# A change to a kernel

A Trainium2 kernel in raw Bass. Each change is traced through the code before it is run; then its result is given, and at the end why.

## The inputs

From the reference program:

~~~python
D_MODEL = 2048
BATCH = 1
SEQ = 256
DEPTH = 2
MIX_WIDTH = D_MODEL
MLSTM_WIDTH = MIX_WIDTH // 2
MLSTM_HEADS = 4
MLSTM_DV = MLSTM_WIDTH // MLSTM_HEADS
MLSTM_DK = MLSTM_DV // 2
MLSTM_CHUNK = 64
POOL_WIDTH = MIX_WIDTH - MLSTM_WIDTH
POOL_WINDOWS = (2, 4, 8, 16)
POOL_GROUP = POOL_WIDTH // len(POOL_WINDOWS)
EVEN_SIZES = (MLSTM_HEADS * MLSTM_DK, MLSTM_HEADS * MLSTM_DK, MLSTM_WIDTH, MLSTM_WIDTH, MLSTM_HEADS, MLSTM_HEADS, POOL_WIDTH)
EVEN_IN = sum(EVEN_SIZES)
GLA_HEADS = 4
GLA_DK_TOTAL = D_MODEL // 2
GLA_DV_TOTAL = D_MODEL
GLA_DK = GLA_DK_TOTAL // GLA_HEADS
GLA_DV = GLA_DV_TOTAL // GLA_HEADS
GLA_GATE_RANK = 16
GLA_TAU = 16.0
GLA_CHUNK = 32
ODD_SIZES = (GLA_DK_TOTAL, GLA_DK_TOTAL, GLA_DV_TOTAL, GLA_DV_TOTAL, GLA_GATE_RANK)
ODD_IN = sum(ODD_SIZES)
PEER_KEYS = 128
PEER_EXPERTS = PEER_KEYS * PEER_KEYS
PEER_HEADS = 8
PEER_QDIM = 256
PEER_HALF = PEER_QDIM // 2
PEER_TOPK = 16
PEER_BLOCK = 128
N_EVEN = (DEPTH + 1) // 2
N_ODD = DEPTH // 2
def setup_inputs(seed: int = 0) -> dict:
    key = jax.random.key(seed)
    ks = jax.random.split(key, 21)
    f32 = jnp.float32
    def nrm(k, shape, std):
        return jax.random.normal(k, shape, f32) * std
    def gain(k, shape):
        return 1.0 + 0.02 * jax.random.normal(k, shape, f32)
    return {
        'x': jax.random.normal(ks[0], (BATCH, SEQ, D_MODEL), f32),
        'e_norm': gain(ks[1], (N_EVEN, D_MODEL)),
        'e_w_in': nrm(ks[2], (N_EVEN, D_MODEL, EVEN_IN), D_MODEL ** -0.5),
        'e_b_igate': nrm(ks[3], (N_EVEN, MLSTM_HEADS), 0.1),
        'e_b_fgate': 3.0 + nrm(ks[4], (N_EVEN, MLSTM_HEADS), 0.5),
        'e_head_gain': gain(ks[5], (N_EVEN, MLSTM_WIDTH)),
        'e_w_pool': nrm(ks[6], (N_EVEN, len(POOL_WINDOWS), POOL_GROUP, POOL_GROUP), POOL_GROUP ** -0.5),
        'e_pool_scale': gain(ks[7], (N_EVEN, POOL_WIDTH)),
        'e_w_out': nrm(ks[8], (N_EVEN, MIX_WIDTH, D_MODEL), MIX_WIDTH ** -0.5),
        'o_norm': gain(ks[9], (N_ODD, D_MODEL)),
        'o_w_in': nrm(ks[10], (N_ODD, D_MODEL, ODD_IN), D_MODEL ** -0.5),
        'o_w_gate': nrm(ks[11], (N_ODD, GLA_GATE_RANK, GLA_DK_TOTAL), GLA_GATE_RANK ** -0.5),
        'o_b_gate': nrm(ks[12], (N_ODD, GLA_DK_TOTAL), 0.1),
        'o_head_gain': gain(ks[13], (N_ODD, GLA_DV_TOTAL)),
        'o_w_out': nrm(ks[14], (N_ODD, GLA_DV_TOTAL, D_MODEL), GLA_DV_TOTAL ** -0.5),
        'f_norm': gain(ks[15], (DEPTH, D_MODEL)),
        'f_w_q': nrm(ks[16], (DEPTH, D_MODEL, PEER_HEADS * PEER_QDIM), D_MODEL ** -0.5),
        'f_sub_keys': nrm(ks[17], (DEPTH, PEER_HEADS, 2, PEER_KEYS, PEER_HALF), PEER_HALF ** -0.5),
        'f_u': nrm(ks[18], (DEPTH, PEER_EXPERTS, D_MODEL), D_MODEL ** -0.5),
        'f_v': nrm(ks[19], (DEPTH, PEER_EXPERTS, D_MODEL), PEER_HEADS ** -0.5),
        'final_norm': gain(ks[20], (D_MODEL,)),
    }
def setup_inputs(seed=0):
    import zlib
    import numpy as np
    out = dict(_drawn_inputs(seed))
    spreads = {}
    factors = {'e_b_igate': 200.0, 'o_head_gain': 28.488, 'final_norm': 23.652}
    for name, (base, spread) in spreads.items():
        noise = np.random.default_rng([zlib.crc32(name.encode()), seed]).standard_normal(out[name].shape)
        drawn = base * np.exp(spread * noise) if base else spread * noise
        out[name] = jnp.asarray(drawn.astype(out[name].dtype))
    for name, factor in factors.items():
        out[name] = (out[name] * factor).astype(out[name].dtype)
    return out
~~~

## The kernel

This version passes the check below. Parts that the changes do not touch are left out, as marked.

~~~python
from contextlib import ExitStack
import concourse.bass as bass
import numpy as np
from concourse import mybir
F32 = mybir.dt.float32
F32R = mybir.dt.float32r
BF16 = mybir.dt.bfloat16
U32 = mybir.dt.uint32
ALU = mybir.AluOpType
ACT = mybir.ActivationFunctionType
AX = mybir.AxisListType
P = 128
D = 2048
T = 256
TB = T // P
KB = D // P
# ... lines 17 to 23 left out
G_TAU = 16.0
G_SUB = 16
N_KEYS = 128
# ... lines 27 to 43 stand in the diff
          ("qk", 1, 32), ("r", 1, 32), ("v", 1, 32), ("out", 1, 32), ("wq", 1, 32),
          ("u", 1, 256), ("vt", 1, 256)]
SLAB0, _n = {}, 0
for _name, _layer, _k in PHASES:
    SLAB0[_name, _layer] = _n
    _n += _k
# ... lines 50 to 56 stand in the diff
E_Q, E_K, E_V, E_SO = 8192, 9216, 10240, 12288
E_PAD, E_PW = 16, 16 + T
E_PT, E_S2, E_S4 = 14336, 16512, 18688
# ... lines 60 to 66 left out
def decoder_kernel(nc, x_in, dense0, dense1, u0, u1, v_tab, keys, gains, last_gain, gates_in, w_pool, inv_count,
                   w_glow, w_gate, out):
    ctx = ExitStack()
    with ctx:
        def sb(name, shape, dt=F32):
            return ctx.enter_context(nc.sbuf_tensor(name, shape, dt))
        def S(name):
            return ctx.enter_context(nc.semaphore(name))
        spill = nc.dram_tensor("x_spill", (P, TB * D), F32).ap()
        big = sb("big", [P, 32768])
        act_hi_t = sb("act_hi_t", [P, KB, T], F32R)
        act_lo_t = sb("act_lo_t", [P, KB, T], F32R)
# ... lines 79 to 81 left out
        w_hi = sb("w_hi", [P, RING, SLAB], F32R)
# ... lines 83 to 85 left out
        iota = sb("iota", [P, TOPK])
        iota2 = sb("iota2", [P, P, 2], BF16)
        ident = sb("ident", [P, P])
        zrow = sb("zrow", [1, P])
        epst = sb("epst", [P, 1])
        credit = sb("credit", [1, 2])
        tri01 = sb("tri01", [P, T])
# ... lines 93 to 107 stand in the diff
        ps = ctx.enter_context(nc.psum_tensor("ps", [P, 8, 512], F32))
        s_x = [S(f"s_x{c}") for c in range(4)]
        s_landed = [S(f"s_landed{s}") for s in range(RING)]
# ... lines 111 to 117 left out
        s_lo = S("s_lo")
        s_used = S("s_used")
        s_evac = S("s_evac")
# ... lines 121 to 136 left out
        s_tk = S("s_tk")
# ... lines 138 to 175 left out
        s_sc = S("s_sc")
        s_cvs = S("s_cvs")
        s_cexp = S("s_cexp")
        s_slots = S("s_slots")
        s_jt_ps = S("s_jt_ps")
        s_jt = S("s_jt")
        s_key1 = S("s_key1")
# ... lines 183 to 188 stand in the diff
        def at(o, n, k=None):
            a = big[:, o:o + n]
            return a if k is None else a.rearrange("p (k t) -> p k t", k=k)
        def pool_bank(j):
            return ps[:, (5, 6, 7, 2)[j // 2], T * (j % 2):T * (j % 2) + T]
# ... lines 194 to 201 left out
            return at(O_V + 1024 * (g % KE_BUFS), 1024, 8)
        G_PER = P // G_SUB
        def exp_count(g):
# ... lines 205 to 212 stand in the diff
        def banks(b, nb):
            return ps[:, b:b + nb, :].rearrange("p b n -> p (b n)")
        G_NORM = [0, 16, 32, 48]
# ... lines 216 to 237 left out
        def _(sp):
            for c in range(4):
                sp.dma_start(at(XT + 1024 * c, 1024), x_in[:, c // 2, 1024 * (c % 2):1024 * (c % 2 + 1)]).then_inc(s_x[c], 16)
            sp.dma_start(gain[:, :], gains).then_inc(s_gain, 16)
            def load(slot, n, src, wait=True):
                if wait:
                    sp.wait_ge(s_used, n - (RING - 1))
                sp.dma_start(w_raw[:, slot, :], src).then_inc(s_landed[slot], 16)
            for layer, (dense, u) in enumerate(((dense0, u0), (dense1, u1))):
                n0 = SLAB0["qk", layer]
                if layer == 0:
                    for s in range(RING):
                        load(s, s, dense[s], wait=False)
                with sp.Fori(1 if layer == 0 else 0, DENSE[layer] // RING) as i:
                    for s in range(RING):
                        load(s, i * RING + (n0 + s), dense[bass.ds(i * RING + s, 1)].rearrange("a p n -> (a p) n"))
                n0 = SLAB0["u", layer]
                with sp.Fori(0, 2 * N_KEYS // RING) as i:
                    for s in range(RING):
# ... lines 257 to 271 stand in the diff
                        sp.wait_ge(s_fin_act, c + 1)
                    else:
                        sp.wait_ge(s_fin, 4 * tb + c + 1 - 2 * tb)
                    sp.dma_start(out[:, tb, 512 * c:512 * (c + 1)], at(F_OUT + D * tb + 512 * c, 512)).then_inc(s_out, 16)
            sp.wait_ge(s_out, 128)
        @block.gpsimd
        def _(pool):
# ... lines 279 to 291 left out
            pool.dma_start(wg[:, :, 0:4], gates_in[:, 0:KB, 0:4]).then_inc(s_consts, 16)
# ... lines 293 to 344 left out
            def exponents():
# ... lines 346 to 349 left out
                pool.tensor_tensor(at(O_QE, 2048).rearrange("p (g t) -> p g t", t=G_SUB), b3,
                                   b3[:, :, mid:mid + 1].broadcast_to([P, 128, G_SUB]), ALU.subtract).then_inc(s_karg, 1)
                for g in range(T // G_SUB):
                    s0, n = g // G_PER * P, G_SUB * (g % G_PER + 1)
                    ref = G_SUB * g + mid
                    if g == 2:
                        for o, t in ((O_QX, P), (O_KX, 0)):
                            pool.tensor_tensor(at(o, 1024, 8), b8[:, :, t:t + P],
                                               b8[:, :, P - 1:P].broadcast_to([P, 8, P]), ALU.subtract).then_inc(s_karg, 1)
                    if g >= KE_BUFS:
                        pool.wait_ge(s_att_ps, att_count(g - KE_BUFS))
                    pool.tensor_tensor(ke_buf(g)[:, :, 0:n], b8[:, :, s0:s0 + n],
                                       b8[:, :, ref:ref + 1].broadcast_to([P, 8, n]), ALU.subtract).then_inc(s_karg, 1)
            for layer in range(2):
                if layer == 1:
                    whole(FILL["h", 1])
                    exponents()
                pool.wait_ge(s_xadd, rows_added(2 * layer + 1, 8))
                for c in range(PIECES):
# ... lines 369 to 379 stand in the diff
                    pool.dma_start(at(O_WGL, 256), w_glow).then_inc(s_consts, 16)
                    pool.dma_start(big[0:G_RANK, O_WGATE:O_WGATE + 1024], w_gate).then_inc(s_consts, 16)
                    pool.dma_start(at(K_KEYS, 2048), keys[1]).then_inc(s_keys, 16)
        @block.scalar
        def _(act):
# ... lines 385 to 390 left out
            def hi(slot, n):
                act.wait_ge(s_landed[slot], (n // RING + 1) * 16 if isinstance(n, int) else (n - slot) * 4 + 16)
                act.activation(w_hi[:, slot, :], w_raw[:, slot, :], ACT.Copy).then_inc(s_hi, 1)
# ... lines 394 to 397 left out
            def ahead(n0):
                hi(0, n0)
                hi(1, n0 + 1)
                flush()
                hi(2, n0 + 2)
                hi(3, n0 + 3)
            def stream(name, layer, nblocks, evac, after=None):
                n0 = SLAB0[name, layer]
                evac(0)
                if after:
                    after(-1)
                def turn(i):
                    hi(0, i * 4 + n0)
                    hi(1, i * 4 + (n0 + 1))
                    evac(i * 2 - 1)
                    if after:
                        after(i * 2 - 2)
                    hi(2, i * 4 + (n0 + 2))
                    hi(3, i * 4 + (n0 + 3))
                    evac(i * 2)
                    if after:
                        after(i * 2 - 1)
                with act.Fori(1, nblocks // 2) as i:
                    turn(i)
                def last():
                    evac(nblocks - 1)
                    if after:
                        after(nblocks - 2)
                        after(nblocks - 1)
                pending[0] = last
            def block_to(name, layer, o, func=ACT.Copy, width=T, skip=0, scale=1.0, hi_part=None):
                n0 = SLAB0[name, layer]
                turnwise = [0]
                def evac(b):
                    if isinstance(b, int):
                        par = b % 2
                        dst = at(o + skip + b * width, T)
                    else:
                        par = 1 - turnwise[0] % 2
                        turnwise[0] += 1
                        dst = big[:, bass.ds(b * width + (o + skip), T)]
# ... lines 439 to 637 left out
            def experts(layer):
                norm(2 * layer + 1, SLAB0["wq", layer])
                qbase = SLAB0["wq", layer]
                sc = at(K_SC, 4096).rearrange("p (b h c n) -> p b h c n", b=TB, h=HEADS, c=2)
                q_turn = [0]
                def q_evac(b):
                    if isinstance(b, int):
                        par = b % 2
                    else:
                        par = 1 - q_turn[0] % 2
# ... lines 648 to 653 left out
                def sc_save(q):
                    if isinstance(q, int):
                        if q < 0:
                            return
                        par, head = q % 2, q // 2
                        act.wait_ge(s_sc_ps, 16 * layer + q + 2)
                        act.activation(sc[:, :, head, par, :], bank(2 + par, T, TB), ACT.Copy).then_inc(s_sc, 1)
                    else:
                        par = s_turn[0] % 2
# ... lines 663 to 665 left out
                        dst = src.rearrange("p (a n) -> p a n", n=P)[:, 0:17:16, :]
                        act.activation(dst, bank(2 + par, T, TB), ACT.Copy).then_inc(s_sc, 1)
                stream("wq", layer, 16, q_evac, after=sc_save)
                ahead(SLAB0["u", layer])
                ubase = SLAB0["u", layer]
                def ge(b, par, first=False):
                    act.wait_ge(s_used, b * 2 + (ubase + 2))
                    dst = at(b * T, T) if isinstance(b, int) else big[:, bass.ds(b * T, T)]
                    act.activation(dst, bank(par, T), ACT.Gelu).then_inc(s_evac, 1)
                act.wait_ge(s_spill, 16 * PIECES * (layer + 1))
                ge(0, 0)
                for s in range(4):
                    hi(s, ubase + 4 + s)
                    if s % 2:
                        ge(s // 2 + 1, (s // 2 + 1) % 2)
                def u_turn(i):
                    for s in range(8):
# ... lines 683 to 721 stand in the diff
            experts(1)
            deviations(4)
            act.wait_ge(s_diag, TB * 4 + 2)
# ... lines 725 to 729 left out
        def _(dve):
# ... lines 731 to 735 left out
            def lo(slot, n):
                dve.wait_ge(s_hi, n + 1)
                dve.tensor_tensor(w_lo[:, slot, :], w_raw[:, slot, :], w_hi[:, slot, :].bitcast(F32),
                                  ALU.subtract).then_inc(s_lo, 1)
            def ahead(n0):
                for s in range(RING):
                    lo(s, n0 + s)
            def stream(name, layer, nslabs):
                n0 = SLAB0[name, layer]
                with dve.Fori(1, nslabs // RING) as i:
                    for s in range(RING):
                        lo(s, i * RING + (n0 + s))
# ... lines 748 to 988 left out
            tk_count = [0]
# ... lines 990 to 993 left out
            def topk_steps(i):
# ... lines 995 to 1022 left out
                if isinstance(i, int):
                    de, dc = e12[:, :, i, :], cv[:, i, :]
                else:
                    de = e12[:, :, bass.ds(i, 1), :].rearrange("p c a k -> p c (a k)")
                    dc = cv[:, bass.ds(i, 1), :].rearrange("p a k -> p (a k)")
                yield lambda: tk_chain(dve.tensor_reduce(de, pick.rearrange("p (c k j) -> p c k j", c=2, j=TOPK), AX.X, ALU.add))
# ... lines 1029 to 1064 stand in the diff
                pairs = rstd[:, :].rearrange("p (t x) -> p t x", x=2)
                for c in range(WPARTS):
# ... lines 1067 to 1159 stand in the diff
                    tb, c = BY_BANK[n]
                    if c < 2:
                        dve.wait_ge(s_used, vbase + 2 * N_KEYS - RING)
                    elif n < 7:
                        dve.wait_ge(s_ypart, 4 * layer + 1 + (n - 4) + 1)
                    else:
                        dve.wait_ge(s_used, vbase + 2 * N_KEYS)
# ... lines 1167 to 1170 left out
                if layer == 1:
                    dve.wait_ge(s_last_gain, 16)
                    dve.wait_ge(s_xadd, rows_added(k, 4))
                    for c in range(2):
                        dve.tensor_tensor(at(F_SCALED + 512 * c, 512), xs(1, c), at(F_GAIN + 512 * c, 512),
                                          ALU.mult).then_inc(s_scaled, 1)
# ... lines 1177 to 1202 left out
        def _(pe):
# ... lines 1204 to 1207 left out
            def half_block(slot, n, b, half, fill=None):
                pe.wait_ge(s_lo, n + 1)
                for k in range(8):
                    kb = 8 * half + k
                    if fill is not None:
                        pe.wait_ge(s_alo, KB * fill + max(kb, 3) + 1)
                    c = slice(P * k, P * (k + 1))
                    ins = three(ps[:, b, 0:T], w_hi[:, slot, c], w_lo[:, slot, c], act_hi_t[:, kb, :],
                                act_lo_t[:, kb, :], start=kb == 0, stop=kb == KB - 1)
                ins.then_inc(s_used, 1)
# ... lines 1218 to 1240 left out
            def v_groups(layer, ngroups):
                n0 = SLAB0["v", layer]
                for g in range(ngroups):
                    if g >= 2:
                        pe.wait_ge(s_vevac, 4 * layer + 2 * (g - 1))
                    for q in range(8):
# ... lines 1247 to 1257 left out
                        ins.then_inc(s_used, 1)
            def turn(k):
                for tb in range(TB):
                    pe.wait_ge(s_diag, TB * k + tb + 1)
# ... lines 1262 to 1264 left out
            def out_gemm(layer, beside):
                n0 = SLAB0["out", layer]
                def piece(g, q, tb):
                    for k in range(2):
                        kb = 2 * q + k
                        if g == 0 and tb == 0:
                            pe.wait_ge(s_alo, KB * FILL["y", layer] + kb + 1)
                        c = slice(512 * k, 512 * (k + 1))
                        t = slice(P * tb, P * (tb + 1))
                        o = bank(OUT_BANKS[layer][g % 2][tb])
                        pe.matmul(o, act_lo_t[:, kb, t], w_hi[:, q % 4, c], start=kb == 0, stop=False)
                        pe.matmul(o, act_hi_t[:, kb, t], w_lo[:, q % 4, c], start=False, stop=False)
                        ins = pe.matmul(o, act_hi_t[:, kb, t], w_hi[:, q % 4, c], start=False, stop=kb == KB - 1)
                    return ins
# ... lines 1279 to 1295 stand in the diff
                turn(0)
                gemm("qk", 0, 8, fill=FILL["h", 0])
                pe.wait_ge(s_pool, POOL_CONSTS)
# ... lines 1299 to 1307 left out
                def scores(h):
                    if h == 0:
                        pe.wait_ge(s_rows, 1)
                        pe.wait_ge(s_vevac, 4)
                        pe.wait_ge(s_evac, BLOCK0["p", 0])
# ... lines 1313 to 1325 left out
                def outputs(h):
# ... lines 1327 to 1332 left out
                    for vt in range(2):
                        v = [at(E_V + 1024 * sb_ + 256 * h + P * vt, P) for sb_ in range(2)]
                        pe.matmul(ps[:, 7, T * vt:T * vt + T], v[0], w[:, 0:T], start=True, stop=True)
                        pe.matmul(ps[:, 7, T * vt + P:T * vt + T], v[1], w[:, T:384], start=False, stop=False,
                                  skip_group_check=True)
# ... lines 1338 to 1357 left out
                def blocks(name, beside):
# ... lines 1359 to 1371 left out
            def odd():
# ... lines 1373 to 1426 left out
                def o_head(h):
# ... lines 1428 to 1431 left out
                    for vt in range(4):
# ... lines 1433 to 1436 left out
                        ins = pe.matmul(ps[:, b, o + P:o + T], v[1], w[1][:, P:T], start=False, stop=False,
                                        skip_group_check=True)
# ... lines 1439 to 1448 left out
                v0 = SLAB0["v", 1]
# ... lines 1450 to 1470 left out
            def experts(layer):
                pe.wait_ge(s_keys, 16 * (layer + 1))
                def key_scores(q, par=None):
                    par = q % 2 if par is None else par
                    pe.wait_ge(s_evac, q + (BLOCK0["wq", layer] + 1))
                    if not (isinstance(q, int) and q < 2):
                        pe.wait_ge(s_sc, q + 16 * layer)
# ... lines 1478 to 1483 left out
                ub, u0_ = BLOCK0["u", layer], SLAB0["u", layer]
                def u_turn(i, after=None):
                    for b in range(4):
                        pe.wait_ge(s_evac, i * 4 + (ub + b - 1))
                        for half in range(2):
                            s = 2 * b + half
# ... lines 1490 to 1495 stand in the diff
                    pe.wait_ge(s_slots, layer + 1)
                    for c in range(2):
                        for tb in range(TB):
                            pe.transpose(ps[:, 3, T * c + P * tb:T * c + P * (tb + 1)],
                                         e12[:, c, HEADS * tb:HEADS * (tb + 1), :].rearrange("p h k -> p (h k)"),
                                         ident[:, :])
                    for tb in range(TB):
                        ins = pe.transpose(ps[:, 4, P * tb:P * (tb + 1)],
# ... lines 1504 to 1572 stand in the diff
                            ins.then_inc(s_ypart, 1)
                if layer == 0:
# ... lines 1575 to 1581 left out
def lay_out(x, e_norm, e_w_in, e_b_igate, e_b_fgate, e_head_gain, e_w_pool, e_pool_scale, e_w_out,
            o_norm, o_w_in, o_w_gate, o_b_gate, o_head_gain, o_w_out,
            f_norm, f_w_q, f_sub_keys, f_u, f_v, final_norm):
    def blocks(w):
# ... lines 1586 to 1630 left out
~~~

## The check

Each version is built for the chip and then run in the instruction-level simulator with its race detector on. The run must end, and the outputs must be finite and agree with the reference within bounds. A version can fail by a data race, a semaphore race, a deadlock, NaN or inf, wrong values, a read of memory that it has not written, or a refusal by the build. The simulator fills memory that was never written with NaN and refuses most reads of bytes that still belong to an earlier tile.

## Change 1, to the kernel above

~~~diff
--- before.py
+++ after.py
@@ -27,17 +27,17 @@
 HEADS = 8
 TOPK = 16
 ITEMS = TB * HEADS
-PARTS = 2
-HALF = N_KEYS // PARTS
-SC_TOKENS = 32
+DIRECT = N_KEYS // 2
+SC_TOKENS = 16
 SC_TURNS = T // SC_TOKENS
 WPARTS = 3
 PIECES = 8
 PIECE = KB * T // PIECES
-SC_FIRST = HALF // 4 + 1
-COEFFS = 2 * HALF + (N_KEYS - HALF)
+SC_FIRST = DIRECT // 4
+V_TURN = 8
 SLAB = 1024
 RING = 4
+HELD = 3
 NEG = -1e30
 PHASES = [("qk", 0, 16), ("v", 0, 16), ("p", 0, 16), ("o", 0, 16), ("out", 0, 32), ("wq", 0, 32),
           ("u", 0, 256), ("vt", 0, 256),
@@ -50,7 +50,9 @@
 BLOCK0, _n = {}, 0
 for _name, _layer, _k in PHASES:
     BLOCK0[_name, _layer] = _n
-    if _name not in ("v", "vt", "out"):
+    if _name == "u":
+        _n += DIRECT
+    elif _name not in ("v", "vt", "out"):
         _n += _k // 2
 DENSE = [sum(k for n, l, k in PHASES if l == layer and n not in ("u", "vt")) for layer in range(2)]
 XT, HT = 0, 4096
@@ -93,15 +95,15 @@
         stdv_base = nc.sbuf_base
         stdv = sb("stdv", [P, T])
         diag = stdv[:, :].rearrange("p (b t) -> p b t", b=TB)
-        key1 = nc.alloc_sbuf_tensor_at("key1", [P, 4, HALF, 2], BF16, offset=stdv_base)
+        key1 = nc.alloc_sbuf_tensor_at("key1", [P, 2, P, 2], BF16, offset=stdv_base)
         rstd = sb("rstd", [P, T])
         small = sb("small", [P, 16])
         ssq, msum, root, rroot = small[:, 0:8], small[:, 8:10], small[:, 10:12], small[:, 12:14]
         e12_base = nc.sbuf_base
         e12 = sb("e12", [P, 2, ITEMS, TOPK])
         cv = sb("cv", [P, ITEMS, TOPK])
-        hot1 = nc.alloc_sbuf_tensor_at("hot1", [P, 4, WPARTS, HALF, 2], BF16, offset=e12_base)
-        hot2 = sb("hot2", [P, 4, P, 2], BF16)
+        hot1 = nc.alloc_sbuf_tensor_at("hot1", [P, 2, WPARTS, P, 2], BF16, offset=e12_base)
+        hot2 = sb("hot2", [P, 2, P, 2], BF16)
         csum = sb("csum", [P, ITEMS])
         jt = sb("jt", [P, 2, T], BF16)
         jw = sb("jw", [P, T // 2, WPARTS, 2], BF16)
@@ -183,6 +185,9 @@
         s_hot1 = S("s_hot1")
         s_hot2 = S("s_hot2")
         s_hot_free = S("s_hot_free")
+        s_ones = S("s_ones")
+        s_gelu = S("s_gelu")
+        s_mix = S("s_mix")
         s_g = S("s_g")
         s_chi = S("s_chi")
         s_clo = S("s_clo")
@@ -205,8 +210,6 @@
             return g + (2 if g < 2 else 4)
         def att_count(g):
             return g + (1 if g < 2 else 2)
-        def sc_turns(layer, part):
-            return (layer * PARTS + part) * SC_TURNS
         def bank(b, n=512, k=None):
             a = ps[:, b, 0:n]
             return a if k is None else a.rearrange("p (k t) -> p k t", k=k)
@@ -257,15 +260,13 @@
                         load(s, i * RING + (n0 + s), u[bass.ds(i * RING + s, 1)].rearrange("a p n -> (a p) n"))
                 n0 = SLAB0["vt", layer]
                 vrows = v_tab[layer].rearrange("(e p) (h n) -> e p h n", p=P, h=2)
-                for h in range(2):
-                    with sp.Fori(0, HALF // RING) as i:
-                        for s in range(RING):
-                            load(s, i * RING + (n0 + HALF * h + s),
-                                 vrows[bass.ds(i * RING + s, 1), :, h, :].rearrange("a p n -> (a p) n"))
-                with sp.Fori(HALF // 4, N_KEYS // 4) as i:
-                    for s in range(2 * RING):
-                        load(s % RING, i * 2 * RING + (n0 + s),
-                             vrows[bass.ds(i * RING + s % RING, 1), :, s // RING, :].rearrange("a p n -> (a p) n"))
+                with sp.Fori(0, (N_KEYS - 4) // 2) as i:
+                    for s in range(RING):
+                        load(s, i * RING + (n0 + s),
+                             vrows[bass.ds(i * 2 + s // 2, 1), :, s % 2, :].rearrange("a p n -> (a p) n"))
+                for s in range(8):
+                    load(s % RING, n0 + 2 * (N_KEYS - 4) + s,
+                         vrows[N_KEYS - 4 + s % 4:N_KEYS - 3 + s % 4, :, s // 4, :].rearrange("a p n -> (a p) n"))
             for tb in range(TB):
                 for c in range(4):
                     if (tb, c) in ((1, 0), (1, 1)):
@@ -369,11 +370,13 @@
                     pool.wait_ge(s_used, SLAB0["wq", layer] + 3 * c + 1)
                     pool.dma_start(spill[:, PIECE * c:PIECE * (c + 1)], at(XT + PIECE * c, PIECE)).then_inc(s_spill, 16)
                 pool.wait_ge(s_spill, 16 * PIECES * (layer + 1))
+                pool.wait_ge(s_slots, layer + 1)
+                pool.memset(at(DIRECT * T, (N_KEYS - DIRECT) * T), 1.0).then_inc(s_ones, 1)
                 for c in range(PIECES):
-                    pool.wait_ge(s_used, SLAB0["vt", layer] + HALF + KB + 4 * c)
+                    pool.wait_ge(s_used, SLAB0["vt", layer] + 2 * KB + RING + 4 * c)
                     pool.dma_start(at(XT + PIECE * c, PIECE), spill[:, PIECE * c:PIECE * (c + 1)]).then_inc(s_reload, 16)
                 if layer == 1:
-                    pool.wait_ge(s_used, SLAB0["vt", 1] + 2 * HALF + RING)
+                    pool.wait_ge(s_used, SLAB0["vt", 1] + N_KEYS + RING)
                     pool.dma_start(at(F_GAIN, D), last_gain).then_inc(s_last_gain, 16)
                 if layer == 0:
                     pool.wait_ge(s_used, SLAB0["qk", 1])
@@ -683,39 +686,54 @@
                         hi(s % 4, i * 8 + (ubase + s))
                         if s % 2:
                             ge(i * 4 + (s // 2 - 1), (s // 2 + 1) % 2)
-                with act.Fori(1, ITEMS) as i:
+                with act.Fori(1, SC_FIRST - 1) as i:
                     u_turn(i)
                 act.wait_ge(s_cvs, layer + 1)
                 act.activation(cv[:, :, :], cv[:, :, :], ACT.Exp).then_inc(s_cexp, 1)
-                with act.Fori(ITEMS, N_KEYS // 4) as i:
-                    u_turn(i)
+                u_turn(SC_FIRST - 1)
+                def inside(b, par):
+                    act.wait_ge(s_used, b * 2 + (ubase + 2))
+                    act.activation(bank(par, T), bank(par, T), ACT.Gelu).then_inc(s_gelu, 1)
+                def mix_turn(i):
+                    for s in range(8):
+                        hi(s % 4, i * 8 + (ubase + s))
+                        if s % 2:
+                            b = i * 4 + (s // 2 - 1)
+                            if isinstance(b, int) and b < DIRECT:
+                                ge(b, b % 2)
+                            else:
+                                inside(b, (s // 2 + 1) % 2)
+                mix_turn(SC_FIRST)
+                with act.Fori(SC_FIRST + 1, N_KEYS // 4) as i:
+                    mix_turn(i)
                 vbase = SLAB0["vt", layer]
-                hi(0, vbase)
-                hi(1, vbase + 1)
-                act.wait_ge(s_g, SC_TURNS * 4 * (2 * layer + 1) + 4)
-                act.wait_ge(s_used, vbase - 1)
                 def c_hi(block_, buf):
                     src = at(block_ * T, T) if isinstance(block_, int) else big[:, bass.ds(block_ * T, T)]
                     act.activation(act_hi_t[:, buf, :], src, ACT.Copy).then_inc(s_chi, 1)
-                for b in range(4):
-                    c_hi(b, b)
-                ge(N_KEYS - 1, 1)
+                hi(0, vbase)
+                hi(1, vbase + 1)
+                act.wait_ge(s_g, SC_TURNS * 4 * (layer + 1) + 4)
+                act.wait_ge(s_used, vbase - 1)
+                c_hi(0, 0)
+                c_hi(1, 1)
+                inside(N_KEYS - 1, 1)
                 hi(2, vbase + 2)
                 hi(3, vbase + 3)
-                for s in range(4, 8):
-                    hi(s % 4, vbase + s)
-                    c_hi(s, s)
-                for h in range(2):
-                    with act.Fori(1 - h, HALF // 8) as i:
-                        for s in range(8):
-                            hi(s % 4, i * 8 + (vbase + HALF * h + s))
-                            c_hi(i * 8 + s, s)
-                act.wait_ge(s_g, SC_TURNS * 8 * (layer + 1) + 4)
-                with act.Fori(HALF // 4, N_KEYS // 4) as i:
-                    for s in range(8):
-                        hi(s % 4, i * 8 + (vbase + s))
-                        if s < 4:
-                            c_hi(i * 4 + s, s)
+                def v_blocks(i, blocks):
+                    for q in blocks:
+                        hi(2 * q % 4, i * 2 * V_TURN + (vbase + 2 * q))
+                        c_hi(i * V_TURN + q, q)
+                        hi(2 * q % 4 + 1, i * 2 * V_TURN + (vbase + 2 * q + 1))
+                v_blocks(0, range(2, V_TURN))
+                act.wait_ge(s_mix, (N_KEYS - DIRECT) * (layer + 1))
+                with act.Fori(1, N_KEYS // V_TURN - 1) as i:
+                    v_blocks(i, range(V_TURN))
+                i = N_KEYS // V_TURN - 1
+                v_blocks(i, range(V_TURN - 4))
+                for s in range(8):
+                    hi(s % 4, vbase + 2 * N_KEYS - 8 + s)
+                    if s < 4:
+                        c_hi(N_KEYS - 4 + s, V_TURN - 4 + s)
             even()
             experts(0)
             odd()
@@ -1029,36 +1047,40 @@
                 yield lambda: tk_chain(dve.tensor_copy(dc, tv))
             def experts(layer):
                 norm(2 * layer + 1, FILL["k", layer], SLAB0["wq", layer])
-                stream("wq", layer, 32)
                 ubase = SLAB0["u", layer]
-                ahead(ubase)
-                dve.wait_ge(s_sc, 16 * (layer + 1) + 1)
-                def u_turn(i, slabs, with_topk):
-                    steps = list(topk_steps(i)) if with_topk else []
-                    if with_topk:
-                        dve.sem_clear(s_tk)
-                        tk_count[0] = 0
+                def topk_turn(item, n0, slabs):
+                    steps = list(topk_steps(item))
+                    dve.sem_clear(s_tk)
+                    tk_count[0] = 0
                     per = -(-len(steps) // len(slabs))
                     for s in slabs:
-                        lo(s % 4, i * 8 + (ubase + s))
+                        lo(s % 4, n0 + s)
                         for _ in range(per):
                             if steps:
                                 steps.pop(0)()
-                u_turn(0, range(4, 8), True)
-                with dve.Fori(1, ITEMS) as i:
-                    u_turn(i, range(8), True)
+                qbase = SLAB0["wq", layer]
+                with dve.Fori(1, 6) as i:
+                    for s in range(RING):
+                        lo(s, i * RING + (qbase + s))
+                dve.wait_ge(s_sc, 16 * layer + 3)
+                topk_turn(0, qbase + 24, range(8))
+                ahead(ubase)
+                dve.wait_ge(s_sc, 16 * (layer + 1) + 1)
+                topk_turn(1, ubase, range(4, 8))
+                with dve.Fori(1, ITEMS - 1) as i:
+                    topk_turn(i + 1, i * 8 + ubase, range(8))
                 chain(dve.tensor_copy(csum[:, :], cv[:, :, 0:1].rearrange("p i k -> p (i k)")))
                 dve.tensor_tensor(cv[:, :, :], cv[:, :, :], csum[:, :].unsqueeze(2).broadcast_to([P, ITEMS, TOPK]),
                                   ALU.subtract).then_inc(s_cvs, 1)
-                lo(0, ubase + 8 * ITEMS)
-                lo(1, ubase + 8 * ITEMS + 1)
+                lo(0, ubase + 8 * (SC_FIRST - 1))
+                lo(1, ubase + 8 * (SC_FIRST - 1) + 1)
                 dve.wait_ge(s_cexp, layer + 1)
                 chain(dve.tensor_reduce(csum[:, :], cv[:, :, :], AX.X, ALU.add))
                 chain(dve.reciprocal(csum[:, :], csum[:, :]))
                 dve.tensor_tensor(cv[:, :, :], cv[:, :, :], csum[:, :].unsqueeze(2).broadcast_to([P, ITEMS, TOPK]),
                                   ALU.mult).then_inc(s_slots, 1)
                 for s in range(2, 8):
-                    lo(s % 4, ubase + 8 * ITEMS + s)
+                    lo(s % 4, ubase + 8 * (SC_FIRST - 1) + s)
                 dve.wait_ge(s_jt_ps, layer + 1)
                 dve.tensor_copy(jt[:, :, :].rearrange("p c t -> p (c t)"), bank(3))
                 chain(dve.tensor_copy(rstd[:, :], bank(4, T)))
@@ -1067,93 +1089,83 @@
                     chain(dve.tensor_copy(jw[:, :, c, :], pairs))
                     if c < WPARTS - 1:
                         chain(dve.tensor_tensor(pairs, pairs, jw[:, :, c, :], ALU.subtract))
-                def spread(part, i, k):
-                    dve.wait_ge(s_hot_free, i * 8 + (sc_turns(layer, part) * 8 + 2 * (k + 1) + 2))
-                    grid = at(HALF * T * part, HALF * T).rearrange("p (e t) -> p e t", t=T)
-                    t0 = i * SC_TOKENS + 8 * k
-                    dst = grid[:, :, t0:t0 + 8] if isinstance(i, int) else grid[:, :, bass.ds(t0, 8)]
-                    dve.tensor_tensor(dst, dst, bank(4 + k).rearrange("p (t e) -> p e t", t=8),
+                done = SC_TURNS * layer
+                mixed0, spread0 = (N_KEYS - DIRECT) * layer, SC_TURNS * 4 * layer + 4
+                def spread(i, k, mixed):
+                    if not (isinstance(mixed, int) and mixed == mixed0):
+                        dve.wait_ge(s_mix, mixed)
+                    dve.wait_ge(s_hot_free, i * 8 + (done * 8 + 2 * (k + 1) + 2))
+                    grid = at(0, N_KEYS * T).rearrange("p (e t) -> p e t", t=T)
+                    t0 = i * SC_TOKENS + 4 * k
+                    dst = grid[:, :, t0:t0 + 4] if isinstance(i, int) else grid[:, :, bass.ds(t0, 4)]
+                    dve.tensor_tensor(dst, dst, bank(4 + k).rearrange("p (t e) -> p e t", t=4),
                                       ALU.mult).then_inc(s_g, 1)
-                def scatter(part, i, s, first=False):
-                    done = sc_turns(layer, part)
-                    if s in (4, 6):
-                        spread(part, i, (s - 4) // 2)
-                    elif s in (0, 2) and not first:
-                        spread(part, i - 1, s // 2 + 2)
+                def one_hots(i, s):
                     dve.wait_ge(s_hot_free, i * 8 + (done * 8 + s + 1))
-                    t0, b = i * SC_TOKENS + 4 * s, 2 * (s % 2)
-                    num = jt[:, :, t0:t0 + 4] if isinstance(i, int) else jt[:, :, bass.ds(t0, 4)]
-                    num = num.rearrange("p c (a x) -> p c a x", x=2)
-                    p0 = i * (SC_TOKENS // 2) + 2 * s
-                    w = jw[:, p0:p0 + 2, :, :] if isinstance(i, int) else jw[:, bass.ds(p0, 2), :, :]
-                    dve.tensor_tensor(key1[:, b:b + 2, :, :],
-                                      iota2[:, HALF * part:HALF * (part + 1), :].unsqueeze(1).broadcast_to([P, 2, HALF, 2]),
-                                      num[:, 0, :, :].unsqueeze(2).broadcast_to([P, 2, HALF, 2]),
+                    t0, p0, b = i * SC_TOKENS + 2 * s, i * (SC_TOKENS // 2) + s, s % 2
+                    num = jt[:, :, t0:t0 + 2] if isinstance(i, int) else jt[:, :, bass.ds(t0, 2)]
+                    w = jw[:, p0:p0 + 1, :, :] if isinstance(i, int) else jw[:, bass.ds(p0, 1), :, :]
+                    w = w.rearrange("p a c x -> p (a c) x")
+                    dve.tensor_tensor(key1[:, b, :, :], iota2[:, :, :], num[:, 0, :].unsqueeze(1).broadcast_to([P, P, 2]),
                                       ALU.is_equal).then_inc(s_key1, 1)
-                    dve.tensor_tensor(hot2[:, b:b + 2, :, :], iota2[:, :, :].unsqueeze(1).broadcast_to([P, 2, P, 2]),
-                                      num[:, 1, :, :].unsqueeze(2).broadcast_to([P, 2, P, 2]),
+                    dve.tensor_tensor(hot2[:, b, :, :], iota2[:, :, :], num[:, 1, :].unsqueeze(1).broadcast_to([P, P, 2]),
                                       ALU.is_equal).then_inc(s_hot2, 1)
                     dve.wait_ge(s_key1, i * 8 + (done * 8 + s + 1))
-                    dve.tensor_tensor(hot1[:, b:b + 2, :, :, :],
-                                      key1[:, b:b + 2, :, :].unsqueeze(2).broadcast_to([P, 2, WPARTS, HALF, 2]),
-                                      w.unsqueeze(3).broadcast_to([P, 2, WPARTS, HALF, 2]),
-                                      ALU.mult).then_inc(s_hot1, 1)
-                def scatter_rest(part):
-                    for k in (2, 3):
-                        spread(part, SC_TURNS - 1, k)
-                dve.wait_ge(s_evac, BLOCK0["u", layer] + HALF)
-                for s in range(8):
-                    lo(s % 4, ubase + 8 * SC_FIRST + s)
-                    scatter(0, 0, s, first=True)
+                    dve.tensor_tensor(hot1[:, b, :, :, :],
+                                      key1[:, b, :, :].unsqueeze(1).broadcast_to([P, WPARTS, P, 2]),
+                                      w.unsqueeze(2).broadcast_to([P, WPARTS, P, 2]), ALU.mult).then_inc(s_hot1, 1)
+                def mix(b, par, spreads):
+                    dve.wait_ge(s_g, spreads)
+                    dve.wait_ge(s_gelu, b + ((N_KEYS - DIRECT) * layer - DIRECT + 1))
+                    dst = at(b * T, T) if isinstance(b, int) else big[:, bass.ds(b * T, T)]
+                    dve.tensor_tensor(dst, dst, bank(par, T), ALU.mult).then_inc(s_mix, 1)
+                def scatter_turn(i):
+                    for s in range(8):
+                        if s % 2:
+                            b = i * 4 + (SC_FIRST * 4 + (s - 5) // 2)
+                            if not (isinstance(b, int) and b < DIRECT):
+                                mix(b, (s - 5) // 2 % 2, i * 4 + (spread0 - 2 + (s + 1) // 2))
+                        lo(s % 4, i * 8 + (ubase + 8 * SC_FIRST + s))
+                        if s in (4, 6):
+                            spread(i, (s - 4) // 2, i * 4 + (mixed0 - 2 + s // 2))
+                        elif s in (0, 2) and not isinstance(i, int):
+                            spread(i - 1, s // 2 + 2, i * 4 + (mixed0 - 2 + s // 2))
+                        one_hots(i, s)
+                dve.wait_ge(s_evac, BLOCK0["u", layer] + DIRECT)
+                dve.wait_ge(s_ones, layer + 1)
+                scatter_turn(0)
                 with dve.Fori(1, SC_TURNS) as i:
-                    for s in range(8):
-                        lo(s % 4, i * 8 + (ubase + 8 * SC_FIRST + s))
-                        scatter(0, i, s)
-                for s in range(4):
-                    lo(s, ubase + 8 * (SC_FIRST + SC_TURNS) + s)
-                scatter_rest(0)
-                for s in range(4, 8):
-                    lo(s % 4, ubase + 8 * (SC_FIRST + SC_TURNS) + s)
-                with dve.Fori(SC_FIRST + SC_TURNS + 1, N_KEYS // 4) as i:
-                    for s in range(8):
-                        lo(s % 4, i * 8 + (ubase + s))
+                    scatter_turn(i)
                 vbase = SLAB0["vt", layer]
-                lo(0, vbase)
-                lo(1, vbase + 1)
+                m0 = N_KEYS * layer
                 def c_lo(block_, m, buf):
                     dve.wait_ge(s_chi, m + 1)
                     src = at(block_ * T, T) if isinstance(block_, int) else big[:, bass.ds(block_ * T, T)]
                     dve.tensor_tensor(act_lo_t[:, buf, :], src, act_hi_t[:, buf, :].bitcast(F32),
                                       ALU.subtract).then_inc(s_clo, 1)
-                m0 = COEFFS * layer
-                scatter(1, 0, 0, first=True)
-                scatter(1, 0, 1, first=True)
-                for b in range(4):
-                    c_lo(b, m0 + b, b)
+                mix(N_KEYS - 2, 0, spread0 + SC_TURNS * 4 - 2)
+                lo(0, vbase)
+                spread(SC_TURNS - 1, 2, mixed0 + N_KEYS - DIRECT - 1)
+                lo(1, vbase + 1)
+                spread(SC_TURNS - 1, 3, mixed0 + N_KEYS - DIRECT - 1)
+                c_lo(0, m0, 0)
+                c_lo(1, m0 + 1, 1)
+                mix(N_KEYS - 1, 1, spread0 + SC_TURNS * 4)
                 lo(2, vbase + 2)
                 lo(3, vbase + 3)
-                scatter(1, 0, 2, first=True)
-                scatter(1, 0, 3, first=True)
-                dve.wait_ge(s_evac, BLOCK0["u", layer] + N_KEYS)
-                for s in range(4, 8):
-                    lo(s % 4, vbase + s)
-                    c_lo(s, m0 + s, s)
-                    scatter(1, 0, s, first=True)
-                with dve.Fori(1, SC_TURNS) as i:
-                    for s in range(8):
-                        lo(s % 4, i * 8 + (vbase + s))
-                        c_lo(i * 8 + s, i * 8 + (m0 + s), s)
-                        scatter(1, i, s)
-                scatter_rest(1)
-                with dve.Fori(0, HALF // 8) as i:
-                    for s in range(8):
-                        lo(s % 4, i * 8 + (vbase + HALF + s))
-                        c_lo(i * 8 + s, i * 8 + (m0 + HALF + s), s)
-                with dve.Fori(HALF // 4, N_KEYS // 4) as i:
-                    for s in range(8):
-                        lo(s % 4, i * 8 + (vbase + s))
-                        if s < 4:
-                            c_lo(i * 4 + s, i * 4 + (m0 + HALF + s), s)
+                def v_blocks(i, blocks):
+                    for q in blocks:
+                        lo(2 * q % 4, i * 2 * V_TURN + (vbase + 2 * q))
+                        c_lo(i * V_TURN + q, i * V_TURN + (m0 + q), q)
+                        lo(2 * q % 4 + 1, i * 2 * V_TURN + (vbase + 2 * q + 1))
+                v_blocks(0, range(2, V_TURN))
+                with dve.Fori(1, N_KEYS // V_TURN - 1) as i:
+                    v_blocks(i, range(V_TURN))
+                v_blocks(N_KEYS // V_TURN - 1, range(V_TURN - 4))
+                for s in range(8):
+                    lo(s % 4, vbase + 2 * N_KEYS - 8 + s)
+                    if s < 4:
+                        c_lo(N_KEYS - 4 + s, m0 + N_KEYS - 4 + s, V_TURN - 4 + s)
                 dve.wait_ge(s_reload, 16 * PIECES * (layer + 1))
                 k = 2 * layer + 2
                 def add(n):
@@ -1279,17 +1291,17 @@
                 for g in range(4):
                     if g >= 2:
                         pe.wait_ge(s_xadd, rows_added(2 * layer + 1, 2 * (g - 1)))
-                    for q in range(8 if g < 3 else 4):
+                    for q in range(8 if g < 3 else 8 - HELD):
                         pe.wait_ge(s_lo, n0 + 8 * g + q + 1)
                         piece(g, q, 0)
                         piece(g, q, 1).then_inc(s_used, 1)
                         if g == 0 and q in beside:
                             beside[q]()
-                for q in range(4, 8):
+                for q in range(8 - HELD, 8):
                     pe.wait_ge(s_lo, n0 + 24 + q + 1)
                     ins = piece(3, q, 0)
                 ins.then_inc(s_ypart, 1)
-                for q in range(4, 8):
+                for q in range(8 - HELD, 8):
                     piece(3, q, 1).then_inc(s_used, 1)
                 turn(2 * layer + 1)
             def even():
@@ -1490,6 +1502,16 @@
                             half_block(s % 4, i * 8 + (u0_ + s), b % 2, half)
                             if after:
                                 after(s)
+                def scatter_turn(i):
+                    for b in range(4):
+                        if isinstance(i, int) and b < 2:
+                            pe.wait_ge(s_evac, ub + DIRECT + b - 1)
+                        else:
+                            pe.wait_ge(s_mix, i * 4 + ((N_KEYS - DIRECT) * layer + b - 1))
+                        for half in range(2):
+                            s = 2 * b + half
+                            scatter(i, s)
+                            half_block(s % 4, i * 8 + (u0_ + 8 * SC_FIRST + s), b % 2, half)
                 def slots(s):
                     if s != 3:
                         return
@@ -1504,69 +1526,65 @@
                                            cv[:, HEADS * tb:HEADS * (tb + 1), :].rearrange("p h k -> p (h k)"),
                                            ident[:, :])
                     ins.then_inc(s_jt_ps, 1)
-                def scatter(part, i, s):
-                    done = sc_turns(layer, part)
+                def scatter(i, s):
+                    done = SC_TURNS * layer
                     if s % 2 == 0:
                         pe.wait_ge(s_g, i * 4 + (done * 4 + s // 2 + 1))
                     pe.wait_ge(s_hot2, i * 8 + (done * 8 + s + 1))
                     pe.wait_ge(s_hot1, i * 8 + (done * 8 + s + 1))
-                    for x in range(4):
-                        t = 4 * (s % 2) + x
+                    for x in range(2):
+                        t = 2 * (s % 2) + x
                         for c in range(WPARTS):
-                            ins = pe.matmul(ps[:, 4 + s // 2, HALF * t:HALF * (t + 1)], hot2[:, t // 2, :, t % 2],
-                                            hot1[:, t // 2, c, :, t % 2], start=c == 0, stop=c == WPARTS - 1)
+                            ins = pe.matmul(ps[:, 4 + s // 2, P * t:P * (t + 1)], hot2[:, s % 2, :, x],
+                                            hot1[:, s % 2, c, :, x], start=c == 0, stop=c == WPARTS - 1)
                     ins.then_inc(s_hot_free, 1)
                 with pe.Fori(0, SC_FIRST - 1) as i:
                     u_turn(i)
                 u_turn(SC_FIRST - 1, slots)
-                with pe.Fori(0, SC_TURNS) as i:
-                    u_turn(i + SC_FIRST, lambda s: scatter(0, i, s))
-                with pe.Fori(SC_FIRST + SC_TURNS, N_KEYS // 4) as i:
-                    u_turn(i)
-                def open_banks(first):
-                    for b in range(first, first + 4):
-                        pe.matmul(ps[:, b, 0:2], zrow[0:1, :], zrow[0:1, 0:2], start=True, stop=False,
-                                  skip_group_check=True)
-                v0, m0 = SLAB0["vt", layer], COEFFS * layer
-                def v_slab(i, s, half, buf):
-                    pe.wait_ge(s_lo, i * 8 + (v0 + s + 1))
-                    for tb in range(TB):
-                        for n in range(2):
-                            ins = v_piece(s, half, buf, tb, n)
-                    ins.then_inc(s_used, 1)
-                def v_piece(s, half, buf, tb, n):
+                scatter_turn(0)
+                with pe.Fori(1, SC_TURNS) as i:
+                    scatter_turn(i)
+                v0, m0 = SLAB0["vt", layer], N_KEYS * layer
+                def v_piece(s, half, buf, tb, n, first=False):
                     t, c = slice(P * tb, P * (tb + 1)), slice(512 * n, 512 * (n + 1))
                     o = bank(4 * half + 2 * n + tb)
-                    pe.matmul(o, act_lo_t[:, buf, t], w_hi[:, s % 4, c], start=False, stop=False, skip_group_check=True)
+                    pe.matmul(o, act_lo_t[:, buf, t], w_hi[:, s % 4, c], start=first, stop=False, skip_group_check=True)
                     pe.matmul(o, act_hi_t[:, buf, t], w_lo[:, s % 4, c], start=False, stop=False, skip_group_check=True)
                     return pe.matmul(o, act_hi_t[:, buf, t], w_hi[:, s % 4, c], start=False, stop=False,
                                      skip_group_check=True)
-                pe.wait_ge(s_evac, ub + N_KEYS)
-                open_banks(0)
-                with pe.Fori(0, SC_TURNS) as i:
-                    for s in range(8):
-                        pe.wait_ge(s_clo, i * 8 + (m0 + s + 1))
-                        v_slab(i, s, 0, s)
-                        scatter(1, i, s)
-                pe.wait_ge(s_g, SC_TURNS * 8 * (layer + 1) + 4)
-                open_banks(4)
-                with pe.Fori(SC_TURNS, 2 * SC_TURNS) as i:
-                    for s in range(8):
-                        pe.wait_ge(s_clo, i * 8 + (m0 + s + 1))
-                        v_slab(i, s, 1, s)
-                def rest(i, slabs):
-                    for s in slabs:
-                        if s < 4:
-                            pe.wait_ge(s_clo, i * 4 + (m0 + HALF + s + 1))
-                        v_slab(i, s, s // 4, s % 4)
-                with pe.Fori(HALF // 4, N_KEYS // 4 - 1) as i:
-                    rest(i, range(8))
-                rest(N_KEYS // 4 - 1, range(4))
-                pe.wait_ge(s_lo, v0 + 2 * N_KEYS)
+                def v_blocks(i, blocks):
+                    for q in blocks:
+                        pe.wait_ge(s_clo, i * V_TURN + (m0 + q + 1))
+                        first = isinstance(i, int) and i == 0 and q == 0
+                        for half in range(2):
+                            s = 2 * q + half
+                            pe.wait_ge(s_lo, i * 2 * V_TURN + (v0 + s + 1))
+                            if first and half:
+                                pe.wait_ge(s_g, SC_TURNS * 4 * (layer + 1) + 4)
+                            for n in (1, 0):
+                                for tb in range(TB):
+                                    if first and not half and n == 0:
+                                        pe.wait_ge(s_mix, (N_KEYS - DIRECT) * (layer + 1) - 1 + tb)
+                                    ins = v_piece(s, half, q, tb, n, first)
+                            ins.then_inc(s_used, 1)
+                v_blocks(0, range(V_TURN))
+                with pe.Fori(1, N_KEYS // V_TURN - 1) as i:
+                    v_blocks(i, range(V_TURN))
+                v_blocks(N_KEYS // V_TURN - 1, range(V_TURN - 4))
+                for s in range(8 - HELD):
+                    if s < 4:
+                        pe.wait_ge(s_clo, m0 + N_KEYS - 4 + s + 1)
+                    pe.wait_ge(s_lo, v0 + 2 * N_KEYS - 8 + s + 1)
+                    for tb in range(TB):
+                        for n in range(2):
+                            ins = v_piece(s, s // 4, V_TURN - 4 + s % 4, tb, n)
+                    ins.then_inc(s_used, 1)
                 for tb in range(TB):
                     for n in range(2):
-                        for s in range(4, 8):
-                            ins = v_piece(s, 1, s % 4, tb, n)
+                        for s in range(8 - HELD, 8):
+                            if tb == 0 and n == 0:
+                                pe.wait_ge(s_lo, v0 + 2 * N_KEYS - 8 + s + 1)
+                            ins = v_piece(s, 1, V_TURN - 4 + s % 4, tb, n)
                             if tb == 1 and n == 1:
                                 ins.then_inc(s_used, 1)
                         if tb == 0 or n == 0:
~~~

### Trace

1. Hunks in order.
 - Constants: `SC_TOKENS = 16` gives `SC_TURNS` 16, `DIRECT` 64, `SC_FIRST` 16, `V_TURN` 8, `HELD` 3.
 - `BLOCK0`: phase u now adds 64.
 - `key1`, `hot1`, `hot2`: reshaped.
 - Semaphores: `s_ones`, `s_gelu`, `s_mix` added; `sc_turns` removed.
 - SP: new order of the vt slabs.
 - Pool: memset of ones in `big`; new thresholds for reload; last_gain's is rewritten with the same value.
 - ACT: `inside` applies Gelu in PSUM banks 0/1; new c_hi order.
 - DVE: one topk turn moves into wq; `mix`, `spread`, `one_hots` and c_lo are rewritten.
 - PE: out tail, `scatter_turn`, start flags and `v_blocks`.

2. Overlays. `key1` is 2·128·2·2 = 1024 bytes, and `stdv` is 256·4 = 1024. `hot1` is 2·3·128·2·2 = 3072 bytes, and e12 plus cv is 2048 + 1024. Does `hot1` overwrite e12 while PE transposes it? DVE passes `dve.wait_ge(s_jt_ps, layer + 1)` first. `hot2` shrinks. The fits are exact.

3. Operands. `w` becomes [P,3,2], then [P,3,128,2] after unsqueeze(2). `num[:, 0, :]` becomes [P,128,2]. PE writes `ps[:, 4 + s // 2, P*t:...]` with t = 0..3, so 4·128 = 512 columns, one bank. The groups in a bank run one after another, so a later start flag clearing the bits harms no finished group. `mix` and `spread` each read one PSUM and one SBUF tensor. `inside` writes fp32 to PSUM from ScalarE, which the Trainium skill's PSUM page allows.

4. Do block counters agree? ACT calls ge for 0, 1, 2, then `u_turn(1..14)` for 3..58, `u_turn(15)` for 59..62, and `mix_turn(16)` for ge(63) and inside 64, 65, 66. Turn 31 reaches 126, and `inside(N_KEYS - 1, 1)` ends it. That is 64 `s_evac` and 64 `s_gelu` per layer, matching the new `BLOCK0` and `b + (64*layer - 64 + 1)`.

5. Topk. DVE wq slabs: 0–3 ahead, Fori(1,6) 4–23, then 24–31 with item 0. Item 0 needs head 0, both halves. The end wait for 16 saves is `16 * (layer + 1) + 1`, so the offset is 1 and `16 * layer + 3` means saves 0 and 1. Item 1 uses slabs 4–7, and the loop carries items 2..15 over slabs 8–119. The scratch addresses of `topk_steps` are in left-out lines.

6. Do mix and spread, both in place on `big`, race on DVE? The Trainium skill says program order alone does not make a DVE read-after-write safe. In turn i, s=1 waits for 4i−1 real spreads (after the offset 4); spread(i−1,2) at s=0 brings exactly 4i−1. At s=5 the count is 4i+1, after spread(i,0). In the other direction s=0 waits 4i−2 mixes, s=2 4i−1, s=4 4i, s=6 4i+1. Turn 0 makes two mixes (64, 65), so those counts fit. For i=0, s=4 the skipped wait has no mix before it; `s_evac` and `s_ones` cover the earlier writers. Turn 15 mixes 122–125, then 126 waits for 62 spreads, spreads (15,2) and (15,3) wait for 63 mixes, and 127 waits for all 64 spreads. Every pair is ordered.

7. The ones. Pool writes columns 16384–32767 after `s_slots`, which follows all topk reads; DVE had waited for every score save, hence PE's key reads. ACT's ge stays below 64·256 = 16384. Nothing overlaps.

8. Banks 0/1. Block 64 on PE waits for evacuation of 62; block 66 waits for `s_mix` 1, that is mix(64); turn i block 64+4i waits 4i−1, that is 62+4i mixed. ACT waits `s_used`, DVE waits `s_gelu`. No two engines meet in one bank.

9. Does turn 0 deadlock? mix(64) at DVE s=5 needs inside(64), which needs slabs 128 and 129 used; their lo and one_hots came at s=0,1. PE slab 132 then needs mix 64, with lo(132) already issued at s=4. One_hots(6) wants scatters 0..4, and scatter 4 is behind that same mix, now done. One_hots(7) wants scatters 0..5; scatter 5 follows slab 132, ready. Inside(65) wants slab 131, whose lo is at s=3. mix(66) in turn 1 needs slabs 132 and 133, whose lo are at s=4,5. The cycle stays open.

10. Hand-over to v. ACT waits `s_g` 64(layer+1)+4 and `s_used` vbase−1, so slab vbase−2 has finished with act buffers 0–7 before c_hi(0) writes buffer 0. inside(127) follows c_hi(1), and DVE's mix(127) follows c_lo(1): no circular wait. PE's first block starts banks 2 and 3, then banks 0 and 1 after mix 63 and 64, then banks 4–7 after all spreads. `first` puts start on one matmul per bank, the first there, so stale bits are cleared once.

11. Buffer reuse. c_hi(8i+q, q) follows hi of slab 16i+2q, whose load waited for `s_used` covering slab 16i+2q−4; the old block's last slab is 16i+2q−15. ACT waits for all mixes before block 8, and blocks below 64 need no mix. c_lo waits `s_chi`, 128 per layer, matching `m0`; PE's `s_clo` uses the same count.

12. Slab order. SP issues 2e+h for 62·4 = 248 slabs, then e=124..127 with h=0, then h=1. PE uses s//4 as half and buffer 4+s%4, and c_hi/c_lo fill buffers 4–7: matched. The tail has 5 single slabs and 3 held: 5+3 = 8 increments. Banks 0–3 end at slab 251, which DVE's unchanged vbase+252 wait needs. Loads for the next phase need vbase+253, available from the fifth slab. `s_ypart` gives 3 here and 1 in out, still 4 per layer; out's 5+3 adds up too.

13. Reload piece c waits for slab 35+4c, so block 17+2c is consumed; it overwrites blocks 2c and 2c+1. last_gain waits 132 slabs, blocks up to 65; `F_GAIN`'s address is left out.

14. Weighed up: the riskiest new access is the shared in-place product, mix against spread, closed by the paired `s_g`/`s_mix` waits whose counts were run in step 6. Left-out addresses (topk scratch, `F_GAIN`) remain the only doubt. The forecast is a pass.

Verdict before the run: it passes the check (chance of passing: 84 in 100).

### Result

The version passed the check. It also gave the right result on a Trainium2 chip.

## Why change 1 passed

A near version failed with a data race:

~~~text
RaceCondition: Single-core race (core 0)
READ(big) without proper synchronization with prior op WRITE(big) which is DVE instruction #1419, but this READ is only synchronized with DVE instructions through #1416.
Prior Instruction I-3745 : DVE TensorTensor wait:S[s_gelu]>=63 out=[dt.float32@big_set+32256:[[32768, 128], [1, 256]]] in=[dt.float32@big_set+32256:[[32768, 128], [1, 256]], dt.float32@ps_set:[[4096, 128], [1, 256]]] op=AluOpType.mult  update:S[s_mix]++1
[cut]
~~~

From that version to this one:

~~~diff
--- before.py
+++ after.py
@@ -1091,5 +1091,8 @@
                         chain(dve.tensor_tensor(pairs, pairs, jw[:, :, c, :], ALU.subtract))
                 done = SC_TURNS * layer
-                def spread(i, k):
+                mixed0, spread0 = (N_KEYS - DIRECT) * layer, SC_TURNS * 4 * layer + 4
+                def spread(i, k, mixed):
+                    if not (isinstance(mixed, int) and mixed == mixed0):
+                        dve.wait_ge(s_mix, mixed)
                     dve.wait_ge(s_hot_free, i * 8 + (done * 8 + 2 * (k + 1) + 2))
                     grid = at(0, N_KEYS * T).rearrange("p (e t) -> p e t", t=T)
@@ -1112,5 +1115,6 @@
                                       key1[:, b, :, :].unsqueeze(1).broadcast_to([P, WPARTS, P, 2]),
                                       w.unsqueeze(2).broadcast_to([P, WPARTS, P, 2]), ALU.mult).then_inc(s_hot1, 1)
-                def mix(b, par):
+                def mix(b, par, spreads):
+                    dve.wait_ge(s_g, spreads)
                     dve.wait_ge(s_gelu, b + ((N_KEYS - DIRECT) * layer - DIRECT + 1))
                     dst = at(b * T, T) if isinstance(b, int) else big[:, bass.ds(b * T, T)]
@@ -1121,10 +1125,10 @@
                             b = i * 4 + (SC_FIRST * 4 + (s - 5) // 2)
                             if not (isinstance(b, int) and b < DIRECT):
-                                mix(b, (s - 5) // 2 % 2)
+                                mix(b, (s - 5) // 2 % 2, i * 4 + (spread0 - 2 + (s + 1) // 2))
                         lo(s % 4, i * 8 + (ubase + 8 * SC_FIRST + s))
                         if s in (4, 6):
-                            spread(i, (s - 4) // 2)
+                            spread(i, (s - 4) // 2, i * 4 + (mixed0 - 2 + s // 2))
                         elif s in (0, 2) and not isinstance(i, int):
-                            spread(i - 1, s // 2 + 2)
+                            spread(i - 1, s // 2 + 2, i * 4 + (mixed0 - 2 + s // 2))
                         one_hots(i, s)
                 dve.wait_ge(s_evac, BLOCK0["u", layer] + DIRECT)
@@ -1140,12 +1144,12 @@
                     dve.tensor_tensor(act_lo_t[:, buf, :], src, act_hi_t[:, buf, :].bitcast(F32),
                                       ALU.subtract).then_inc(s_clo, 1)
-                mix(N_KEYS - 2, 0)
+                mix(N_KEYS - 2, 0, spread0 + SC_TURNS * 4 - 2)
                 lo(0, vbase)
-                spread(SC_TURNS - 1, 2)
+                spread(SC_TURNS - 1, 2, mixed0 + N_KEYS - DIRECT - 1)
                 lo(1, vbase + 1)
-                spread(SC_TURNS - 1, 3)
+                spread(SC_TURNS - 1, 3, mixed0 + N_KEYS - DIRECT - 1)
                 c_lo(0, m0, 0)
                 c_lo(1, m0 + 1, 1)
-                mix(N_KEYS - 1, 1)
+                mix(N_KEYS - 1, 1, spread0 + SC_TURNS * 4)
                 lo(2, vbase + 2)
                 lo(3, vbase + 3)
~~~

`big` is multiplied in place twice. `mix` scales one 256-column block of all tokens; `spread` scales four tokens of all 128 blocks. Each pair crosses, both run on DVE, and the product is right only if the second reads what the first wrote. The Trainium skill's vector page says the DVE drain makes no same-engine read-after-write safe, so a semaphore must order them.

The near version lacked those waits. Its message names the prior write at `+32256`, block 126, with `wait:S[s_gelu]>=63`: `mix(N_KEYS - 2, 0)` in layer 0. The reader is cut. Likely it is `spread(SC_TURNS - 1, 2)`, the next DVE operation in program order that reads `big`; "only synchronized with DVE instructions through #1416" means it waited for nothing that covers the mix.

The passing version puts `dve.wait_ge(s_mix, mixed)` in `spread` and `dve.wait_ge(s_g, spreads)` in `mix`. That spread now waits for `mixed0 + N_KEYS - DIRECT - 1`, 63 mixes, which are blocks 64 to 126. Mix 127 waits for `spread0 + SC_TURNS * 4`, all 64 spreads of the layer. In the turns each threshold equals what DVE has already issued, so none can block for ever. The one skipped wait, turn 0 at s=4, has no mix of its layer before it.

The trace in hindsight. The forecast was right. Step 6 decided it: it asked whether the two in-place products race, cited the DVE rule, and matched the `s_mix` thresholds, and the `s_g` ones at s=1, s=5 and in the tail, to the issue order, including the last spreads at 63 mixes, the very place where the near version failed. Steps 8 to 10 close the bank, deadlock and start-flag risks. Not one step is false. Steps 5 and 13 left the top-k scratch and the address of `F_GAIN` open, in lines left out; the passing check and the right chip result show no fault there.

To carry over. When two DVE instructions update crossing slices of one buffer in place, count for each whether a semaphore wait covers every earlier instruction of the other kind, first trip and tail included, because DVE program order does not make the read safe.
